# A change to a kernel

A Trainium2 kernel in Tile. Each change is traced through the code before it is run; then its result is given, and at the end why.

## The inputs

From the reference program:

~~~python
D_MODEL = 1024
BATCH = 1
SEQ = 256
DEPTH = 2
EPS = 1e-6
NEG_INF = -1e30
HEAD_DIM = 64
ATT_HEADS = 8
ATT_WIDTH = ATT_HEADS * HEAD_DIM
MOBA_BLOCK = 256
MOBA_TOPK = 3
MOBA_Q_CHUNK = 32
ROPE_THETA = 10000.0
CONV_WIDTH = 256
CONV_GROUPS = 4
CONV_KERNEL = 31
GLA_HEADS = 4
GLA_DK = 64
GLA_DV = 64
GLA_KWIDTH = GLA_HEADS * GLA_DK
GLA_VWIDTH = GLA_HEADS * GLA_DV
GLA_GATE_RANK = 16
GLA_TAU = 16.0
GLA_CHUNK = 64
MIX_WIDTH = ATT_WIDTH + CONV_WIDTH + GLA_VWIDTH
IN_WIDTH = 3 * ATT_WIDTH + 2 * CONV_WIDTH + 2 * GLA_KWIDTH + 2 * GLA_VWIDTH + GLA_GATE_RANK
D_FF = 2816
FFN_RES = 0.5
N_MOD = 9
CHUNK = 64
N_MEM = 256
Q_BLOCK = 128
NORM_EPS = 1e-6
NEG_INF_2 = -1e30
A_HEADS = 4
A_DK = 128
A_DV = 128
A_QK = A_HEADS * A_DK
A_V = A_HEADS * A_DV
SHORT_CONV = 4
B_WIDTH = 512
B_BLOCKS = 8
B_BLOCK_DIM = B_WIDTH // B_BLOCKS
B_CONV = 4
LRU_C = 8.0
C_HEADS = 4
C_DK = 64
C_DV = 2 * C_DK
D_HEADS = 4
Q_LORA = 256
KV_LORA = 128
D_NOPE = 64
D_ROPE = 32
D_DV = 128
X_HEADS = 4
def setup_inputs(seed=0):
    out = dict(first_inputs(seed))
    for name, value in second_inputs(seed + 1).items():
        if name != "x":
            out[name + "_2"] = value
    return out
def setup_inputs(seed=0):
    import zlib
    import numpy as np
    out = dict(_drawn_inputs(seed))
    spreads = {}
    factors = {'ffn1_norm': 4.182,
     'mix_norm': 3.017,
     'q_norm': 8.0,
     'k_norm': 8.0,
     'conv_b': 7.437,
     'conv_norm_g': 5.67,
     'conv_norm_b': 8.0,
     'gla_gate_b': 7.625,
     'gla_out_norm': 7.562,
     'ffn2_norm': 4.762,
     'norm_mix_2': 5.161,
     'norm_x_2': 8.0,
     'norm_mem_2': 8.0,
     'x_q_norm_2': 8.0,
     'x_k_norm_2': 8.0,
     'norm_ffn_2': 5.277,
     'ev_o_norm_2': 8.0,
     'ev_conv_b_b_2': 2.903,
     'ev_gate_a_b_2': 8.0,
     'ev_gate_x_b_2': 8.0,
     'od_c_q_norm_2': 8.0,
     'od_c_k_norm_2': 8.0,
     'od_lam_q1_2': 64.0,
     'od_lam_k1_2': 64.0,
     'od_c_sub_norm_2': 64.0,
     'od_q_lat_norm_2': 8.0,
     'od_kv_lat_norm_2': 8.0,
     'od_d_q_norm_2': 21.365,
     'od_d_k_norm_2': 8.0,
     'od_lam_q2_2': 3.559,
     'od_lam_k2_2': 3.521}
    for name, (base, spread) in spreads.items():
        noise = np.random.default_rng([zlib.crc32(name.encode()), seed]).standard_normal(out[name].shape)
        drawn = base * np.exp(spread * noise) if base else spread * noise
        out[name] = __import__('jax').numpy.asarray(drawn.astype(out[name].dtype))
    for name, factor in factors.items():
        out[name] = (out[name] * factor).astype(out[name].dtype)
    return out
~~~

## The kernel

This version passes the check below. Parts that the changes do not touch are left out, as marked.

~~~python
import math
from collections import defaultdict
from contextlib import ExitStack, contextmanager
import numpy as np
import concourse.bass as bass
import concourse.tile as tile
from concourse import mybir
F32 = mybir.dt.float32
F32R = mybir.dt.float32r
BF16 = mybir.dt.bfloat16
I32 = mybir.dt.int32
AF = mybir.ActivationFunctionType
ALU = mybir.AluOpType
AX = mybir.AxisListType
PSUM = bass.MemoryType.PSUM
P = 128
S = 256
D = 1024
NK = D // P
FF = 2816
NF = FF // P
PIECE = 8
PPT = 1
EPS = 1e-6
NEG = -1e30
EXPS, SILUS, GELUS = 6, 18, 11
TABLE_SETS = {AF.Exp: EXPS, AF.Ln: EXPS, AF.Silu: SILUS, AF.Tanh: SILUS, AF.Sin: SILUS, AF.Gelu_apprx_tanh: GELUS}
N_TILES = 550
GRAIN = 3
BANKS = {"pj": 4, "sc": 2, "ms": 2}
def _ceil(a, b):
    return -(-a // b)
def _fm(a):
    return a.reshape(-1, P).T
def _two(a):
    return np.tile(a, 2).reshape(P, 1)
def _rows(a):
    return np.tile(a.reshape(1, -1), (P, 1))
def _taps(a):
    t, c = a.shape
    return a.T.reshape(c // P, P, t).transpose(1, 0, 2).reshape(P, -1)
def _col96(a):
    out = np.zeros((P, 1), a.dtype)
    out[:96, 0] = a
    return out
COLS = (
# ... lines 47 to 63 left out
COL_AT = {}
# ... lines 65 to 68 left out
N_COLS = _at
# ... lines 70 to 116 left out
CONSTS = _constants()
def _pack_block(inp, desc, out):
    if desc is None:
        return
    name, layer, row, pieces = desc
    w = inp[name][layer]
    for to, frm, width in pieces:
        out[:, to : to + width] = w[row : row + P, frm : frm + width]
class Thread:
    def __init__(self, gen):
        self.gen, self.done, self.value = gen, False, None
    def step(self):
        try:
            next(self.gen)
        except StopIteration as e:
            self.done, self.value = True, e.value
        return self.done
class Kernel:
    def __init__(self, ctx, tc, aps):
# ... lines 136 to 140 left out
        pool = lambda name, bufs, **kw: ctx.enter_context(tc.tile_pool(name=name, bufs=bufs, **kw))
# ... lines 142 to 155 left out
    def t(self, pool, shape, dtype, tag, bufs=None):
        self.uid += 1
        kw = {} if bufs is None else {"bufs": bufs}
        return pool.tile(shape, dtype, tag=tag, name=f"{tag}_{self.uid}", **kw)
    def w(self, tag, shape=(P, S), dtype=F32, bufs=None):
        if bufs is None:
            bufs = 2
            if tuple(shape) == (P, S) and dtype == F32:
                tag, bufs = "s", self.shorts
        return self.t(self.ph, list(shape), dtype, tag, bufs)
    def spare(self, i):
        return self.t(self.hm, [P, S], F32, f"m{'hl'[i // 8]}{i % 8}")
    def bank(self, tag="ms"):
        self.live[tag] += 1
        return self.t(self.pps, [P, 512], F32, tag, BANKS[tag])
    def free(self, n=1, tag="pj"):
        self.live[tag] -= n
    def room(self, n=1, tag="pj"):
        for _ in range(200):
            if self.live[tag] + n <= BANKS[tag]:
                break
            yield
    @contextmanager
    def phase(self, name, shorts=14):
        old = self.ph
        self.live = dict.fromkeys(BANKS, 0)
        self.shorts = shorts
        with self.tc.tile_pool(name=name, bufs=1, reuse_waits="tile") as p:
            self.ph = p
            yield
        self.ph = old
    def col(self, name, i=0, n=None):
        at, width = COL_AT[name]
        return self.cols[:, at + i : at + (width if n is None else i + n)]
    def const(self, name):
        return self.cst[name]
    def load_consts(self, group, pool, dtype=None):
        values, at = CONSTS[group]
        c = self.t(pool, list(values.shape), F32, "c_" + group, 1)
        self.nc.sync.dma_start(c, self.aps["consts_" + group])
        if dtype is not None:
            b = self.t(self.cp, list(values.shape), dtype, "b_" + group)
            self.nc.vector.tensor_copy(b, c)
            c = b
        return {k: c[:, a : a + n] for k, (a, n) in at.items()}
    def order_after(self, ins, names):
        dep = mybir.DependencyInfo(mybir.DependencyClass.NoSync, mybir.DependencyReason.DATA)
        for n in names:
            self.tc.add_manual_dep(ins, n, dep, reason="table set")
    def tables(self, which):
        if which == self.table_set:
            return
        nc = self.nc
        load = mybir.InstLoadActFuncSet(name=nc.get_next_instruction_name(), act_func_set_id=which, ins=[], outs=[])
        nc.scalar.add_instruction(load)
        self.order_after(load, self.table_users or ([self.table_load] if self.table_load else []))
        self.table_set, self.table_load, self.table_users = which, load.name, []
    def act(self, out, in_, func, **kw):
        assert TABLE_SETS[func] == self.table_set, (func, self.table_set)
        ins = self.nc.scalar.activation(out, in_, func, **kw).ins
        self.order_after(ins, [self.table_load])
        self.table_users.append(ins.name)
    def hold(self, which):
        while self.table_set != which or self.switching:
            yield
        self.holds += 1
    def release(self):
        self.holds -= 1
    def switch(self, which):
        self.switching = True
        while self.holds:
            yield
        self.switching = False
        self.tables(which)
    def setup(self):
        nc, cp = self.nc, self.cp
        self.cols = self.t(cp, [P, N_COLS], F32, "cols")
        nc.sync.dma_start(self.cols, self.aps["cols"])
        self.eps = self.t(cp, [P, 1], F32, "eps")
        nc.vector.memset(self.eps, EPS)
        self.ones = self.t(cp, [P, P], F32, "ones")
        nc.vector.memset(self.ones, 1.0)
    def load_fm(self, name, pool, tag, bufs=None):
        out = []
        for k in range(NK):
            x = self.t(pool, [P, S], F32, f"{tag}{k}", bufs)
            self.nc.sync.dma_start(x, self.aps[name][k * P : (k + 1) * P])
            out.append(x)
        return out
    def _piece(self):
        nc = self.nc
        q = self.npiece % PPT
        if q == 0:
            assert self.npiece // PPT < N_TILES
            self.raw = self.t(self.rawp, [P, PPT, PIECE * P], F32, "raw")
            nc.sync.dma_start(self.raw, self.aps["wstream"][self.npiece // PPT].rearrange("p (a b) -> p a b", a=PPT))
        wh = self.t(self.wp, [P, PIECE * P], F32R, "wh")
        wl = self.t(self.wp, [P, PIECE * P], F32R, "wl")
        src = self.raw[:, q, :]
        a = nc.scalar.activation(wh, src, AF.Copy).ins
        b = nc.vector.tensor_tensor(wl, src, wh, op=ALU.subtract).ins
        if self.pins:
            self.order_after(a, self.pins[:1])
            self.order_after(b, self.pins[1:])
        self.npiece += 1
        self.ready.append((wh, wl))
    def block(self, name, layer, row, col, n=1):
        if self.nblk % PIECE + n > PIECE:
            pad = PIECE - self.nblk % PIECE
            self.order += [None] * pad
            self.nblk += pad
        i = self.nblk
        while self.npiece * PIECE < min(i + n + 2 * PIECE, N_TILES * PPT * PIECE):
            self._piece()
        for j in range(n):
            self.order.append((name, layer, row, ((0, col + j * P, P),) if isinstance(col, int) else col))
        self.nblk += n
        wh, wl = self.ready[i // PIECE]
        o = (i % PIECE) * P
        return wh[:, o : o + n * P], wl[:, o : o + n * P]
    def mm(self, out, lhsT, rhs, start=True, stop=True):
        self.nc.tensor.matmul(out, lhsT, rhs, start=start, stop=stop, skip_group_check=True)
    def mm3(self, out, a, b, start, stop):
        self.mm(out, a[0], b[0], start, False)
        self.mm(out, a[0], b[1], False, False) if a[0].shape[1] == P else self.mm(out, a[1], b[0], False, False)
        self.mm(out, a[1], b[0], False, stop) if a[0].shape[1] == P else self.mm(out, a[0], b[1], False, stop)
    def split(self, src, tag, bufs=2, pool=None):
        hi = self.t(pool or self.ph, [P, S], F32R, tag + "h", bufs)
        lo = self.t(pool or self.ph, [P, S], F32R, tag + "l", bufs)
        self.nc.scalar.activation(hi, src, AF.Copy)
        self.mark = self.nc.vector.tensor_tensor(lo, src, hi, op=ALU.subtract).ins.name
        return hi, lo
    def split_h(self, src, k):
        hi = self.t(self.xs, [P, S], F32R, f"xh{k}")
        lo = self.t(self.xs, [P, S], F32R, f"xl{k}")
        self.nc.scalar.activation(hi, src, AF.Copy)
        self.nc.vector.tensor_tensor(lo, src, hi, op=ALU.subtract)
        return hi, lo
    def weave(self, main):
        self.threads = []
        m = Thread(main)
        while not m.done or self.threads:
            if not m.done:
                m.step()
            for t in list(self.threads):
                if t.step():
                    self.threads.remove(t)
        return m.value
    def start(self, gen):
        t = Thread(gen)
        self.threads.append(t)
        return t
    def join(self, *threads):
        while not all(t.done for t in threads):
            yield
    def g_proj(self, h, name, layer, col, nk=NK, tag="pj"):
        if tag == "pj":
            yield from self.room()
        ps = self.bank(tag)[:, :S]
        for k in range(nk):
            self.mm3(ps, self.block(name, layer, k * P, col), h[k], k == 0, k == nk - 1)
            if k % GRAIN == GRAIN - 1:
                yield
        return ps
    def proj(self, *args, **kw):
        return self.whole(self.g_proj(*args, **kw))
    def whole(self, g):
        while True:
            try:
                next(g)
            except StopIteration as e:
                return e.value
    def g_proj_tok(self, h, name, layer, col, n, nk=NK):
        yield from self.room(2)
        ps = [self.bank("pj")[:, : n * P] for _ in range(2)]
        for k in range(nk):
            wh, wl = self.block(name, layer, k * P, col, n)
            for t in range(2):
                xh, xl = (a[:, t * P : (t + 1) * P] for a in h[k])
                self.mm(ps[t], xh, wh, k == 0, False)
                self.mm(ps[t], xh, wl, False, False)
                self.mm(ps[t], xl, wh, False, k == nk - 1)
                if n == 4 or t:
                    yield
        return ps
    def square(self, x, k):
        nc = self.nc
        sq = self.t(self.np, [P, S], F32, "sq", 3)
        nc.scalar.activation(sq, x, AF.Square)
        if 0 < k < NK - 2:
            s = self.t(self.np, [P, S], F32, "sqa", 2)
            nc.vector.tensor_tensor(s, self.sqs.pop(), sq, op=ALU.add)
            sq = s
        self.sqs.append(sq)
    def stats(self, out=None, units=0):
        nc = self.nc
        ps = self.bank()[:, :S]
        for n, sq in enumerate(self.sqs):
            self.mm(ps, self.ones, sq, n == 0, n == 2)
        self.sqs = []
        for _ in range(units):
            next(self.filler, None)
        self.rs = self.t(self.np, [P, S], F32, "rs", 1) if out is None else out
        self.act(self.rs, ps, AF.Ln, bias=self.eps, scale=1.0 / D)
        self.act(self.rs, self.rs, AF.Exp, scale=-0.5)
        self.pins = (self.table_users[-1],)
    def normed(self, x, k, gain, shift=None, rs=None, pool=None, tag="x"):
        nc = self.nc
        u = self.t(self.np, [P, S], F32, "u", 2)
# ... lines 365 to 389 left out
    def g_rstd(self, srcs, ones, scale, parts=slice(0, P)):
        nc = self.nc
        sqs = []
        for src, rows in srcs:
# ... lines 394 to 399 left out
        for n, sq in enumerate(sqs):
            self.mm(ss[parts], ones, sq[parts], n == 0, n == len(sqs) - 1)
        yield
        r = self.w("rs")
# ... lines 404 to 408 left out
    def g_rms2(self, srcs, gains, ones, scale, free=0):
        nc = self.nc
        sqs = []
        for src in srcs:
            sq = self.w("rsq")
            nc.scalar.activation(sq, src, AF.Square)
            sqs.append(sq)
        yield from self.hold(EXPS)
        yield
        ss = self.bank()
        for n, sq in enumerate(sqs):
            self.mm(ss[:, n * S : (n + 1) * S], ones, sq, n == 0, True)
        yield
        r = self.w("rs2", (P, 2 * S))
        self.act(r, ss, AF.Ln, bias=self.eps, scale=scale)
        self.act(r, r, AF.Exp, scale=-0.5)
        self.release()
        yield
        out = []
        for n, (src, gain) in enumerate(zip(srcs, gains)):
            o = self.w("rms")
            nc.vector.scalar_tensor_tensor(o, src, gain, r[:, n * S : (n + 1) * S], op0=ALU.mult, op1=ALU.mult)
            out.append(o)
        self.free(free)
        return out
    def g_rms(self, ps, ones, scale, gain, parts=slice(0, P), free=0):
        r = yield from self.g_rstd([(ps, parts)], ones, scale, parts)
        out = self.w("rms")
        self.nc.vector.scalar_tensor_tensor(out[parts], ps, gain, r[parts], op0=ALU.mult, op1=ALU.mult)
        self.free(free)
        return out
    def residual(self, ps, x, f, gate):
        y = x[f]
        if gate is None:
            self.nc.vector.tensor_tensor(y, ps, x[f], op=ALU.add)
        else:
            self.nc.vector.scalar_tensor_tensor(y, ps, gate[:, f : f + 1], x[f], op0=ALU.mult, op1=ALU.add)
        if not self.last:
            self.square(y, f)
        return y
    def accumulators(self):
        b = [self.bank("pj") for _ in range(4)]
        return [b[f % 4][:, (f // 4) * S : (f // 4 + 1) * S] for f in range(NK)]
    def g_out(self, o, order, name, layer, x, gate=None, units=0):
        get = lambda k: o[k].value if isinstance(o[k], Thread) else o[k]
        early, late = order[:-1], order[-1]
        acc, todo, fresh = [None] * 4, [[] for _ in range(4)], set(range(4))
        def add(b):
            if acc[b] is None:
                acc[b] = self.bank("pj")
            for k in todo[b]:
                for half in range(2):
                    self.mm3(acc[b][:, half * S : (half + 1) * S], self.block(name, layer, k * P, (b + 4 * half) * P), get(k),
                             b in fresh, False)
                    fresh.discard(b)
            todo[b] = []
        for k in early:
            if isinstance(o[k], Thread):
                yield from self.join(o[k])
            for b in range(4):
                todo[b].append(k)
                if acc[b] is not None or self.live["pj"] < BANKS["pj"]:
                    add(b)
                    yield
        for b in range(4):
            if acc[b] is None:
                yield from self.room()
                add(b)
        if isinstance(o[late], Thread):
            yield from self.join(o[late])
        for half in range(2):
            for b in range(4):
                f = b + 4 * half
                out = acc[b][:, half * S : (half + 1) * S]
                self.mm3(out, self.block(name, layer, late * P, f * P), get(late), False, True)
                self.residual(out, x, f, gate)
        self.stats(units=units)
        return x
    def ffn(self, x, wi, wo, layer, gain, shift=None, gate=None, between=None, units=0, last=False):
        nc = self.nc
        with self.phase(f"ffn{self.uid}"):
            acc, hs = None, []
            for j in range(NF):
                if j == 0:
                    h, (pa, pb) = self.whole(self.g_first(x, gain, shift, [(wi, layer, 0), (wi, layer, FF)]))
                    self.tables(SILUS)
                else:
                    pa = self.proj(h, wi, layer, j * P, tag="sc")
                    pb = self.proj(h, wi, layer, FF + j * P, tag="ms")
                sa = self.w("sa")
                self.act(sa, pa, AF.Silu)
                m = self.w("m")
                nc.vector.tensor_tensor(m, pb, sa, op=ALU.mult)
                hs.append(self.split(m, "hs", 4))
                if between is not None:
                    between(j)
                if acc is None:
                    self.live["pj"] = 0
                    acc = self.accumulators()
                if 0 < j:
                    for f in range(NK):
                        self.mm3(acc[f], self.block(wo, layer, (j - 1) * P, f * P), hs[j - 1], j == 1 and f < 4, False)
            self.tables(EXPS)
            self.last = last
            for f in range(NK):
                self.mm3(acc[f], self.block(wo, layer, (NF - 1) * P, f * P), hs[-1], False, True)
                self.residual(acc[f], x, f, gate)
            if not last:
                self.stats(units=units)
        return x
    def ada_tile(self, layer, t):
        nc = self.nc
        raw = self.t(self.adaraw, [P, D], F32, "adaraw", self.ada_bufs)
        nc.sync.dma_start(raw, self.aps["adastream"][layer * 72 + t])
        ins = nc.vector.scalar_tensor_tensor(raw, raw, 1.0, self.cact, op0=ALU.mult, op1=ALU.mult,
                                             accum_out=self.mod[layer][t // 8][:, t % 8 : t % 8 + 1]).ins
        if self.mark:
            self.order_after(ins, [self.mark])
    def ada_finish(self, layer, i):
        nc = self.nc
        m = self.mod[layer][i]
        at = COL_AT[f"ada_b{layer}"][0] + 8 * i
        nc.vector.tensor_tensor(m, m, self.cols[:, at : at + 8], op=ALU.add)
        norm = ("ffn1_norm", "mix_norm", "ffn2_norm")[i // 3]
        if i % 3 == 1:
            nc.vector.scalar_tensor_tensor(m, m, 1.0, self.col(f"{norm}{layer}"), op0=ALU.add, op1=ALU.mult)
        elif i % 3 == 2 and i != 5:
            nc.vector.tensor_scalar(m, m, 0.5, None, op0=ALU.mult)
        return m
    def make_ada(self, rows):
        for layer, i in rows:
            self.mod[layer][i] = self.t(self.adap, [P, 8], F32, f"mod{layer}_{i}")
            for t in range(8 * i, 8 * i + 8):
                self.ada_tile(layer, t)
                if t % 8 == 7:
                    self.ada_finish(layer, i)
                yield
    def g_rope_tables(self, name, inv, pool):
        nc = self.nc
# ... lines 548 to 562 left out
        for c in (c1, c2, c3):
            nc.vector.scalar_tensor_tensor(a, n, -c, a, op0=ALU.mult, op1=ALU.add)
        nc.vector.tensor_scalar(a, a, math.pi, -math.pi, op0=ALU.min, op1=ALU.max)
        yield
        sin, cos = (self.t(pool, [P, S], F32, n) for n in ("sin", "cos"))
# ... lines 568 to 589 left out
        return outs
    def g_softmax(self, heads, scale, mask, bias=None):
        nc = self.nc
        spans = [(0, P), (P, 3 * P)] if mask is not None else [(0, S), (S, 2 * S)]
        width = spans[1][1]
        scs, out = [], []
        for q, k in heads:
            sc = self.bank("sc")
            for t, (a, b) in enumerate(spans):
                self.mm(sc[:, a:b], q[:, t * P : (t + 1) * P], k[:, : b - a], t == 0, mask is None or bias is not None)
                if mask is not None and bias is None:
                    self.mm(sc[:, b - P : b], self.bf["ident"], mask, False, True)
            scs.append(sc)
            yield
        for sc in scs:
            src = sc
            if bias is not None:
                src = self.w("scb", (P, width))
                nc.vector.scalar_tensor_tensor(src, bias[0], bias[1], sc[:, :width], op0=ALU.mult, op1=ALU.add)
            mx = self.w("mx", (P, 2), bufs=6)
            for t, (a, b) in enumerate(spans):
                nc.vector.tensor_reduce(mx[:, t : t + 1], src[:, a:b], axis=AX.X, op=ALU.max, negate=True)
            nc.vector.tensor_scalar(mx, mx, scale, None, op0=ALU.mult)
            out.append((src, mx))
        yield
        res = []
        for src, mx in out:
            e = self.w("e", (P, width), bufs=self.n_e)
            sm = self.w("sm", (P, 2), bufs=6)
            for t, (a, b) in enumerate(spans):
                self.act(e[:, a:b], src[:, a:b], AF.Exp, bias=mx[:, t : t + 1], scale=scale,
                                     accum_out=sm[:, t : t + 1])
            res.append((e, sm))
        yield
        for e, sm in res:
            nc.vector.reciprocal(sm, sm)
        return res, spans
    def g_weigh(self, ps, spans, vs, po, parts=(slice(0, P),)):
        nc = self.nc
        width = spans[1][1]
        full = width == 512
        order = [(0, 0), (1, 0), (1, 1)] if not full else [(0, 0), (1, 0), (0, 1), (1, 1)]
        ptss = []
        for p in ps:
            pt = self.bank()
            for i, (t, m) in enumerate(order):
                src = p[:, spans[t][0] + m * P : spans[t][0] + (m + 1) * P]
                nc.tensor.transpose(pt[:, i * P : (i + 1) * P], src, self.const("ident"))
            pts = self.w("pts", (P, width), bufs=3)
            nc.scalar.activation(pts, pt[:, :width], AF.Copy)
            ptss.append(pts)
            yield
        po.append(self.bank()[:, :S])
        outs = [po[0][a] for a in parts]
        for v, pts, out in zip(vs, ptss, outs):
            self.mm(out, v[0], pts[:, :S], True, False)
        for v, pts, out in zip(vs, ptss, outs):
            if full:
                self.mm(out, v[1], pts[:, S:512], False, True)
            else:
                self.mm(out[:, P:S], v[1], pts[:, S : S + P], False, True)
        yield
    def g_attend(self, heads, vs, scale, mask, po, parts=(slice(0, P),)):
        res, spans = yield from self.g_softmax(heads, scale, mask)
        for e, sm in res:
            for t, (a, b) in enumerate(spans):
                self.nc.vector.tensor_scalar(e[:, a:b], e[:, a:b], sm[:, t : t + 1], None, op0=ALU.mult)
        yield
        yield from self.g_weigh([e for e, _ in res], spans, vs, po, parts)
    def mixer(self, x, l):
        with self.phase(f"mix{l}", 20):
            self.n_e = 4
            return self.weave(self.g_mixer(x, l))
    def g_mixer(self, x, l):
        nc = self.nc
        W = "mix_w_in"
        o = [None] * 8
        pad, sr = [], []
        cols = [(W, l, c + i * P) for i in range(2) for c in (1792, 1536)]
        h, ps = yield from self.g_first(x, self.mod[l][4], self.mod[l][3], cols)
        self.tables(SILUS)
        for i in range(2):
            g, a = ps[2 * i], ps[2 * i + 1]
            s = self.w("sg")
            self.act(s, g, AF.Tanh, scale=0.5)
            p = self.w("pad", (P, 30 + S))
            nc.gpsimd.memset(p[:, :30], 0.0)
            nc.vector.scalar_tensor_tensor(p[:, 30:], s, 1.0, a, op0=ALU.add, op1=ALU.mult)
            self.free(2)
            pad.append(p)
        for i in range(2):
            r = yield from self.g_proj(h, W, l, 2816 + i * P)
            s = self.w("sr", bufs=2)
            self.act(s, r, AF.Silu)
            self.free()
            sr.append(s)
        self.tables(EXPS)
        conv = self.start(self.g_conv(pad, l))
        ps = self.bank("pj")
        for k in range(NK):
            c = slice((l * NK + k) * 16, (l * NK + k + 1) * 16)
            self.mm3(ps[:16, :S], (self.smallh[:, c], self.smalll[:, c]), h[k], k == 0, k == NK - 1)
        cg = self.w("cg", bufs=1)
        nc.vector.tensor_copy(cg[:16], ps[:16, :S])
        self.free()
        gates = [self.start(self.g_gla_gate(cg, l, i)) for i in range(2)]
        pv = yield from self.g_proj_tok(h, W, l, 2560, 2)
        vt = []
        for t in range(2):
            v = self.w("cv", bufs=2)
            nc.scalar.activation(v, pv[t], AF.Copy)
            self.free()
            vt.append(v)
        for i in range(2):
            cq = yield from self.g_proj(h, W, l, 2048 + i * P)
            ck = yield from self.g_proj(h, W, l, 2304 + i * P)
            o[6 + i] = self.start(self.g_gla(cq, ck, vt, gates[i], sr[i], l, i))
        pv = yield from self.g_proj_tok(h, W, l, 1024, 4)
        va = []
        for t in range(2):
            v = self.w("va", (P, 512))
            nc.scalar.activation(v, pv[t], AF.Copy)
            self.free()
            va.append(v)
        for i in range(4):
            q = yield from self.g_proj(h, W, l, i * P)
            k = yield from self.g_proj(h, W, l, 512 + i * P)
            o[i] = self.start(self.g_pair(q, k, va, l, i))
        yield from self.join(conv)
        o[4], o[5] = conv.value
        return (yield from self.g_out(o, [6, 7, 4, 5, 0, 1, 2, 3], "mix_w_out", l, x, self.mod[l][5], units=self.units[l, 1]))
    def g_conv(self, pad, l):
        nc = self.nc
        taps = self.w("taps", (P, 62), bufs=1)
        nc.vector.tensor_scalar(taps, self.col(f"conv_w{l}"), 0.5, None, op0=ALU.mult)
        ns = []
        for i in range(2):
            tap = lambda j: taps[:, 31 * i + j : 31 * i + j + 1]
            y = self.w("cy")
            nc.vector.tensor_scalar(y, pad[i][:, :S], tap(0), self.col(f"conv_b{l}", i, 1), op0=ALU.mult, op1=ALU.add)
            for j in range(1, 31):
                nc.vector.scalar_tensor_tensor(y, pad[i][:, j : j + S], tap(j), y, op0=ALU.mult, op1=ALU.add)
                if j % 3 == 2:
                    yield
            pm = self.bank()[:, :S]
            self.mm(pm, self.const("b64"), y)
            yield
            nc.vector.tensor_tensor(y, y, pm, op=ALU.subtract)
            ns.append((yield from self.g_rms(y, self.const("b64"), 1.0, self.col(f"conv_norm_g{l}", i, 1))))
        out = []
        self.tables(SILUS)
        for i in range(2):
            s = self.w("cs")
            self.act(s, ns[i], AF.Silu, bias=self.col(f"conv_norm_b{l}", i, 1))
            ns[i] = s
        self.tables(EXPS)
        for i in range(2):
            out.append(self.split(ns[i], "ob"))
        yield
        return out
    def g_gla_gate(self, cg, l, i):
        nc = self.nc
        pz = self.bank()[:, :S]
        self.mm(pz, self.gatew[:, l * S + i * P : l * S + (i + 1) * P], cg[:16])
        yield
        gb = self.col(f"gla_gate_b{l}", i, 1)
        z = self.w("gz")
        nc.scalar.activation(z, pz, AF.Abs, bias=gb)
        mn = self.w("gmn")
        nc.vector.tensor_scalar(mn, pz, gb, 0.0, op0=ALU.add, op1=ALU.min)
        self.act(z, z, AF.Exp, scale=-1.0)
        self.act(z, z, AF.Ln, bias=1.0)
        yield
        nc.vector.tensor_tensor(mn, mn, z, op=ALU.subtract)
        G = self.w("gG")
        nc.vector.tensor_tensor_scan(G, self.const("scan"), mn, 0.0, op0=ALU.mult, op1=ALU.add)
        yield
        eG, emG, dG = self.w("geG"), self.w("gemG"), self.w("gdG")
        self.act(eG, G, AF.Exp, scale=1.0 / 16.0)
        self.act(emG, G, AF.Exp, scale=-1.0 / 16.0)
        G4 = G.rearrange("p (c t) -> p c t", c=4)
        nc.vector.tensor_tensor(dG.rearrange("p (c t) -> p c t", c=4), G4[:, :, 63:64].broadcast_to([P, 4, 64]), G4,
                                op=ALU.subtract)
        self.act(dG, dG, AF.Exp, scale=1.0 / 16.0)
        yield
        return eG, emG, dG
    def g_gla(self, cq, ck, vt, gate, sr, l, i):
        nc = self.nc
        ident = self.const("ident")
        yield from self.join(gate)
        eG, emG, dG = gate.value
        qt, kt, ke = self.w("gqt"), self.w("gkt"), self.w("gke")
        nc.vector.tensor_tensor(ke, ck, dG, op=ALU.mult)
        nc.vector.scalar_tensor_tensor(qt, cq, 0.125, eG, op0=ALU.mult, op1=ALU.mult)
        nc.vector.tensor_tensor(kt, ck, emG, op=ALU.mult)
        self.free(2)
        yield
        pk = self.bank()[:, :S]
        for t in range(2):
            nc.tensor.transpose(pk[:, t * P : (t + 1) * P], ke[:, t * P : (t + 1) * P], ident)
# ... lines 790 to 793 left out
        for hh in range(2):
# ... lines 795 to 799 left out
            A = self.w("gA")
# ... lines 801 to 831 left out
    def g_pair(self, pq, pk, va, l, i):
        b64 = self.const("b64")
        q, k = yield from self.g_rms2([pq, pk], [self.col(f"q_norm{l}"), self.col(f"k_norm{l}")], b64, 1.0, 2)
        q, k = yield from self.g_rope([q, k], *self.rope1, self.const("half"))
        r = [slice(64 * n, 64 * n + 64) for n in range(2)]
        po = []
        vs = [[va[t][:, i * P + 64 * n : i * P + 64 * n + 64] for t in range(2)] for n in range(2)]
        yield from self.g_attend([(q[a], k[a]) for a in r], vs, 0.125, self.bf["causal"], po, r)
        return self.split(po[0], "oa", 4)
# ... lines 841 to 858 left out
    def g_memory(self, l):
        self.mem = []
        for k in range(NK):
            m = self.w("memt", bufs=2)
            self.nc.sync.dma_start(m, self.aps["memT"][k * P : (k + 1) * P])
            yield
            self.mem.append(self.normed(m, k, self.col(f"norm_mem{l}"), None, self.rmem, self.hm, "m"))
            yield
    def g_filler(self):
        nc = self.nc
        W = "x_wkv_2"
# ... lines 870 to 895 left out
    def g_keys(self, l):
        for kk in self.keys:
            r = yield from self.g_rstd([(kk, slice(0, P))], self.ones, 1.0 / P)
            self.nc.vector.scalar_tensor_tensor(kk, kk, self.col(f"x_k_norm{l}"), r, op0=ALU.mult, op1=ALU.mult)
            yield
    def cross(self, x, l):
        with self.phase(f"cross{l}", 16):
            self.n_e = 3
            return self.weave(self.g_cross(x, l))
    def g_cross(self, x, l):
        ks, vs = self.keys, self.values
        if l == 0:
            self.start(self.g_memory(1))
        def head(ps, i):
            q = yield from self.g_rms(ps, self.ones, 1.0 / P, self.col(f"x_q_norm{l}"), free=1)
            po = []
            yield from self.g_attend([(q, ks[i])], [[v[:, i * P : (i + 1) * P] for v in vs]], P**-0.5, None, po)
            return self.split(po[0], "xo", 4)
        h, ps = yield from self.g_first(x, self.col(f"norm_x{l}"), None, [("x_wq_2", l, i * P) for i in range(4)])
        o = [self.start(head(p, i)) for i, p in enumerate(ps)]
        return (yield from self.g_out(o, [0, 1, 2, 3], "x_wo_2", l, x, units=self.units[2 + l, 1]))
    def g_conv4(self, ps, taps, bias, y):
        nc = self.nc
# ... lines 919 to 931 left out
    def softplus(self, out, z, shape):
        nc = self.nc
        a, u, v = self.w("spa", shape), self.w("spu", shape), self.w("spv", shape)
        nc.scalar.activation(a, z, AF.Abs)
        self.act(a, a, AF.Exp, scale=-1.0)
        nc.vector.tensor_scalar(u, a, 1.0, None, op0=ALU.add)
        self.act(v, u, AF.Ln)
        nc.vector.tensor_scalar(u, u, -1.0, None, op0=ALU.add)
        nc.vector.tensor_tensor(a, a, u, op=ALU.subtract)
        nc.vector.tensor_tensor(v, v, a, op=ALU.add)
        nc.vector.scalar_tensor_tensor(out, z, 0.0, v, op0=ALU.max, op1=ALU.add)
    def even(self, x):
        with self.phase("even", 18):
            return self.weave(self.g_even(x))
    def g_even(self, x):
        nc = self.nc
        W = "ev_w_in_2"
# ... lines 949 to 966 left out
        def short(ps, n, i):
            y = yield from self.g_conv4(ps, self.col("ev_conv_qkv", 4 * (n + i), 4), None, self.w("c4a", bufs=8))
            yield from self.hold(SILUS)
            self.act(y, y, AF.Silu)
            self.release()
            return y
        def operands(i, first=None):
            out = []
            for j, n in enumerate((0, 4, 8)):
                ps = first[j] if first else (yield from self.g_proj(h, W, 0, (n + i) * P))
                out.append(self.start(short(ps, n, i)))
            return out
        def z(i):
            ps = yield from self.g_proj(h, W, 0, 1536 + i * P)
            sz = self.spare(i)
            self.act(sz, ps, AF.Silu)
            self.free()
            return sz
        def pair(ops, i):
            yield from self.switch(SILUS)
            szs = []
            for n in range(2):
                szs.append((yield from z(i + n)))
            for n in range(2):
                yield from self.join(*ops[n])
            return [[t.value for t in ops[n]] + [szs[n]] for n in range(2)]
        def deltas(ops, i):
            yield from self.room()
            po = {"bank": self.bank("pj"), "fresh": True, "left": 2}
            for n in range(2):
                o[i + n] = self.start(self.g_delta(ops[n], gates, i + n, po))
        a = yield from operands(0, first)
        b = yield from operands(1)
        yield from self.join(gates)
        ops = yield from pair([a, b], 0)
        yield from self.switch(EXPS)
# ... lines 1003 to 1017 left out
        yield from self.switch(SILUS)
        yield from self.join(*xb)
        yield from self.switch(GELUS)
        for i in range(4):
# ... lines 1022 to 1028 left out
        for i in range(4):
            o[4 + i] = self.start(self.g_lru(xb[i].value, gel[i], lc, i))
        return (yield from self.g_out(o, [4, 5, 6, 7, 0, 1, 2, 3], "ev_w_out_2", 0, x, units=self.units[2, 0]))
    def g_gates(self, pb):
        nc = self.nc
        rows = self.w("brows", bufs=1)
# ... lines 1035 to 1075 left out
        g, _, ncum, _, _ = gates
# ... lines 1077 to 1112 left out
    def g_lru(self, gates, gel, lc, i):
# ... lines 1114 to 1119 left out
        nc.vector.scalar_tensor_tensor(a2, a2, 1.0, th, op0=ALU.add, op1=ALU.mult)
        nc.vector.tensor_scalar(a2, a2, -0.25, 2.0**-62, op0=ALU.mult, op1=ALU.max)
        yield
        self.act(a2, a2, AF.Ln)
# ... lines 1124 to 1131 left out
    def g_delta(self, ops, gates, i, pair):
# ... lines 1133 to 1141 left out
        _, beta, _, becum, kds = gates.value
# ... lines 1143 to 1151 left out
        for t, n, rows, cc in chunks:
            self.mm(pk[rows, t * 64 : t * 64 + 64], kn[:, cc], kb[:, cc], t == 0, True)
        for t, n, rows, cc in chunks:
# ... lines 1155 to 1161 left out
        NT = self.w("NT", (P, 2, 64))
# ... lines 1163 to 1180 left out
        for t, n, rows, cc in chunks:
# ... lines 1182 to 1207 left out
        for t, n, rows, cc in chunks:
# ... lines 1209 to 1221 left out
        for c, (t, n, rows, cc) in enumerate(chunks):
# ... lines 1223 to 1254 left out
    def odd(self, x):
        with self.phase("odd", 20):
            self.n_e = 6
            return self.weave(self.g_odd(x))
    def g_odd(self, x):
        nc = self.nc
        W = "od_w_in_2"
# ... lines 1262 to 1268 left out
        def kv_latent():
            kv = yield from self.g_rms(pkv, self.ones, 1.0 / P, self.col("od_kv_lat_norm"), free=1)
            return self.split(kv, "kv")
# ... lines 1272 to 1307 left out
        for t in range(2):
# ... lines 1309 to 1311 left out
            vc.append(a)
        yield from self.join(kv, ql, krot)
        kv, ql, krot = kv.value, ql.value, krot.value[0]
        yield from self.room(2)
# ... lines 1316 to 1331 left out
        for i in range(4):
# ... lines 1333 to 1342 left out
            o[i] = self.start(self.g_diff(q, k, vc, dist, lm, sub, i))
        return (yield from self.g_out(o, [4, 5, 6, 0, 1, 2, 7, 3], "od_w_out_2", 0, x, units=self.units[3, 0]))
    def g_q_latent(self, pq):
        r = yield from self.g_rstd([(p, slice(0, P)) for p in pq], self.ones, 1.0 / 256)
        out = []
        for i in range(2):
            a = self.w("qlat")
            self.nc.vector.scalar_tensor_tensor(a, pq[i], self.col("od_q_lat_norm", i, 1), r, op0=ALU.mult, op1=ALU.mult)
            out.append(self.split(a, "ql"))
            self.free()
        yield
        return out
# ... lines 1355 to 1386 left out
        slope = 2.0 ** (-8.0 * (i + 1) / 4)
        r = [slice(64 * n, 64 * n + 64) for n in range(2)]
        res, spans = yield from self.g_softmax([(q[a], k[a]) for a in r], 0.125, self.bf["chunked"], (dist, -8.0 * slope))
        (e1, s1), (e2, s2) = res
        nc.vector.tensor_scalar(s2, s2, lm, None, op0=ALU.mult)
        for t, (a, b) in enumerate(spans):
            nc.vector.tensor_scalar(e2[:, a:b], e2[:, a:b], s2[:, t : t + 1], None, op0=ALU.mult)
            nc.vector.scalar_tensor_tensor(e1[:, a:b], e1[:, a:b], s1[:, t : t + 1], e2[:, a:b],
                                           op0=ALU.mult, op1=ALU.subtract)
        yield
        po = []
        yield from self.g_weigh([e1], spans, [[a[:, i * P : (i + 1) * P] for a in vc]], po)
        on = yield from self.g_rms(po[0], self.ones, 1.0 / P, sub)
        return self.split(on, "yc", 4)
    def g_prepare(self):
        nc = self.nc
        yield from self.g_mem_stats()
        yield from self.g_memory(0)
        self.cst = self.load_consts("both", self.cp)
        self.cst.update(self.load_consts("first", self.adap))
        self.bf = self.load_consts("masks", self.ph, BF16)
        yield
        raw = self.w("smallraw", (P, 320), bufs=1)
        nc.sync.dma_start(raw, self.aps["smallw"])
        self.smallh = self.t(self.cp, [P, 320], F32R, "smallh")
        self.smalll = self.t(self.cp, [P, 320], F32R, "smalll")
        nc.scalar.activation(self.smallh, raw, AF.Copy)
        nc.vector.tensor_tensor(self.smalll, raw, self.smallh, op=ALU.subtract)
        self.gatew = self.t(self.adap, [16, 2 * S], F32, "gatew")
        nc.sync.dma_start(self.gatew, self.aps["gatew"])
        yield
        self.rope1 = yield from self.g_rope_tables("positions", self.const("inv"), self.adap)
    def g_prepare2(self):
        self.rope2 = yield from self.g_rope_tables("positions_2", self.const("inv2"), self.late)
    def run(self, stop=None):
        nc = self.nc
        self.setup()
        self.mod = [[None] * 9, [None] * 9]
        ada_ctx = ExitStack()
        self.adap = ada_ctx.enter_context(self.tc.tile_pool(name="ada", bufs=1))
        self.cact = self.t(self.adap, [P, D], F32, "cact")
        nc.sync.dma_start(self.cact, self.aps["c"].partition_broadcast(P))
        self.tables(SILUS)
        self.act(self.cact, self.cact, AF.Silu)
        self.units = defaultdict(int, {(0, 0): 2, (0, 1): 2, (0, 2): 1, (1, 0): 1, (2, 1): 3, (2, 2): 2, (3, 0): 1})
        self.filler = self.g_filler()
        x = self.load_fm("xT", self.xp, "x")
        with self.tc.tile_pool(name="ada0", bufs=1) as self.adaraw:
            self.ada_bufs = 8
            for _ in self.make_ada([(0, 0), (0, 1)]):
                pass
        self.adaraw, self.ada_bufs = self.adap, 2
        self.tables(EXPS)
        for k in range(NK):
            self.square(x[k], k)
        self.stats()
        def between(gens):
            left = [0.0] * len(gens)
            def go(j):
                for n, (gen, per) in enumerate(gens):
                    left[n] += per / (NF - 1)
                    while left[n] >= 1.0 - 1e-6 or j == NF - 1:
                        left[n] -= 1.0
                        if next(gen, self) is self:
                            break
            return go
        done = lambda name: name == stop
        for l in range(2):
            m = self.mod[l]
            rows = {0: ([(0, i) for i in range(2, 8)], [(0, 8), (1, 0), (1, 1), (1, 2)]),
                    1: ([(1, i) for i in range(3, 8)], [(1, 8)])}[l]
            gens = [[(self.make_ada(r), 8 * len(r))] for r in rows]
            if l == 0:
                gens[0].append((self.g_prepare(), 38))
            x = self.ffn(x, "ffn1_w_in", "ffn1_w_out", l, m[1], m[0], LazyGate(self, l, 2), between(gens[0]), self.units[l, 0],
                         done(f"f1_{l}"))
            if done(f"f1_{l}"):
                break
            x = self.mixer(x, l)
            if done(f"mx_{l}"):
                break
            x = self.ffn(x, "ffn2_w_in", "ffn2_w_out", l, m[7], m[6], LazyGate(self, l, 8), between(gens[1]), self.units[l, 2],
                         done(f"f2_{l}"))
            if done(f"f2_{l}"):
                break
        else:
            ada_ctx.close()
            self.late = self.ctx.enter_context(self.tc.tile_pool(name="late", bufs=1))
            self.cst.update(self.load_consts("second", self.late))
            ada_ctx = ExitStack()
            for l in range(2):
                x = self.even(x) if l == 0 else self.odd(x)
                if done(f"m2_{l}"):
                    break
                x = self.cross(x, l)
                if done(f"xa_{l}"):
                    break
                last = l == 1 or done(f"f3_{l}")
                x = self.ffn(x, "ffn_w_in_2", "ffn_w_out_2", l, self.col(f"norm_ffn{l}"), units=self.units[2 + l, 2], last=last,
                             between=None if l else between([(self.g_prepare2(), 5)]))
                if last:
                    break
        for k in range(NK):
            nc.sync.dma_start(self.aps["out_0_dram"][k * P : (k + 1) * P], x[k])
        ada_ctx.close()
class LazyGate:
    def __init__(self, kernel, layer, i):
        self.k, self.layer, self.i = kernel, layer, i
    def __getitem__(self, key):
        return self.k.mod[self.layer][self.i][key]
def build(stop=None):
    import concourse.bacc as bacc
    nc = bacc.Bacc("TRN2", target_bir_lowering=False, num_devices=1)
    shapes = {
        "wstream": ((N_TILES, P, PPT * PIECE * P), F32),
        "adastream": ((144, P, D), F32),
        "cols": ((P, N_COLS), F32),
        "c": ((D,), F32),
        "xT": ((D, S), F32),
        "memT": ((D, S), F32),
        "positions": ((S,), I32),
        "positions_2": ((S,), I32),
        "smallw": ((P, 320), F32),
        "gatew": ((16, 2 * S), F32),
        "lruw": ((P, 8 * P), F32),
    }
    shapes.update({"consts_" + g: (v.shape, F32) for g, (v, _) in CONSTS.items()})
    aps = {n: nc.dram_tensor(n, s, dt, kind="ExternalInput").ap() for n, (s, dt) in shapes.items()}
    aps["out_0_dram"] = nc.dram_tensor("out_0_dram", (D, S), F32, kind="ExternalOutput").ap()
    with tile.TileContext(nc) as tc, ExitStack() as ctx:
        k = Kernel(ctx, tc, aps)
        k.run(stop)
    return nc, k.order
def arrays(inp, order):
    inp = {n: np.asarray(a) for n, a in inp.items()}
    stream = np.zeros((N_TILES, P, PPT * PIECE * P), np.float32)
    for i, desc in enumerate(order):
        t, b = divmod(i, PPT * PIECE)
        _pack_block(inp, desc, stream[t, :, b * P : (b + 1) * P])
    ada = inp["ada_w"].transpose(0, 2, 1).reshape(144, P, D)
    small = [inp["mix_w_in"][l][:, 3072:3088].reshape(NK, P, 16).transpose(1, 0, 2).reshape(P, -1) for l in range(2)]
    small.append(inp["ev_w_in_2"][0][:, 2048:2056].reshape(NK, P, 8).transpose(1, 0, 2).reshape(P, -1))
    lru = np.zeros((P, 8, P), np.float32)
    for n, name in enumerate(("ev_gate_a_w_2", "ev_gate_x_w_2")):
        for b in range(8):
            o = 64 * (b % 2)
            lru[o : o + 64, 4 * n + b // 2, o : o + 64] = inp[name][0][b]
    return {
# ... lines 1535 to 1547 left out
def kernel(**inputs):
    from concourse.bass_utils import run_bass_kernel_spmd
    nc, order = build()
    r = run_bass_kernel_spmd(nc, [arrays(inputs, order)], core_ids=[0])
    out = np.asarray(r.results[0]["out_0_dram"])
    return np.ascontiguousarray(out.T)[None]
~~~

## The check

Each version is built for the chip and then run in the instruction-level simulator with its race detector on. The run must end, and the outputs must be finite and agree with the reference within bounds. A version can fail by a data race, a semaphore race, a deadlock, NaN or inf, wrong values, a read of memory that it has not written, or a refusal by the build. The simulator fills memory that was never written with NaN and refuses most reads of bytes that still belong to an earlier tile. Tile gives a tile its slot at its first write; tiles of one tag take their slots in the order in which the code first writes them, while other ready work may be reordered; a deadlock over slots is found when the kernel is built.

## Change 1, to the kernel above

~~~diff
--- before.py
+++ after.py
@@ -291,8 +291,8 @@
         self.nc.scalar.activation(hi, src, AF.Copy)
         self.nc.vector.tensor_tensor(lo, src, hi, op=ALU.subtract)
         return hi, lo
-    def weave(self, main):
-        self.threads = []
+    def weave(self, main, *others):
+        self.threads = [Thread(g) for g in others]
         m = Thread(main)
         while not m.done or self.threads:
             if not m.done:
@@ -656,10 +656,14 @@
                 self.nc.vector.tensor_scalar(e[:, a:b], e[:, a:b], sm[:, t : t + 1], None, op0=ALU.mult)
         yield
         yield from self.g_weigh([e for e, _ in res], spans, vs, po, parts)
-    def mixer(self, x, l):
+    def mixer(self, x, l, rows=()):
+        def spread(gen, every):
+            for _ in gen:
+                for _ in range(every):
+                    yield
         with self.phase(f"mix{l}", 20):
             self.n_e = 4
-            return self.weave(self.g_mixer(x, l))
+            return self.weave(self.g_mixer(x, l), spread(self.make_ada(rows), 60 // max(1, len(rows))))
     def g_mixer(self, x, l):
         nc = self.nc
         W = "mix_w_in"
@@ -717,7 +721,7 @@
             o[i] = self.start(self.g_pair(q, k, va, l, i))
         yield from self.join(conv)
         o[4], o[5] = conv.value
-        return (yield from self.g_out(o, [6, 7, 4, 5, 0, 1, 2, 3], "mix_w_out", l, x, self.mod[l][5], units=self.units[l, 1]))
+        return (yield from self.g_out(o, [6, 7, 4, 5, 0, 1, 2, 3], "mix_w_out", l, x, LazyGate(self, l, 5), units=self.units[l, 1]))
     def g_conv(self, pad, l):
         nc = self.nc
         taps = self.w("taps", (P, 62), bufs=1)
@@ -1453,16 +1457,16 @@
         done = lambda name: name == stop
         for l in range(2):
             m = self.mod[l]
-            rows = {0: ([(0, i) for i in range(2, 8)], [(0, 8), (1, 0), (1, 1), (1, 2)]),
-                    1: ([(1, i) for i in range(3, 8)], [(1, 8)])}[l]
-            gens = [[(self.make_ada(r), 8 * len(r))] for r in rows]
+            rows = {0: ([(0, i) for i in (2, 3, 4, 6, 7)], [(0, 5)], [(0, 8), (1, 0), (1, 1), (1, 2)]),
+                    1: ([(1, i) for i in range(3, 8)], [], [(1, 8)])}[l]
+            gens = [[(self.make_ada(r), 8 * len(r))] for r in (rows[0], rows[2])]
             if l == 0:
                 gens[0].append((self.g_prepare(), 38))
             x = self.ffn(x, "ffn1_w_in", "ffn1_w_out", l, m[1], m[0], LazyGate(self, l, 2), between(gens[0]), self.units[l, 0],
                          done(f"f1_{l}"))
             if done(f"f1_{l}"):
                 break
-            x = self.mixer(x, l)
+            x = self.mixer(x, l, rows[1])
             if done(f"mx_{l}"):
                 break
             x = self.ffn(x, "ffn2_w_in", "ffn2_w_out", l, m[7], m[6], LazyGate(self, l, 8), between(gens[1]), self.units[l, 2],
~~~

### Trace

1. The hunks, in order.
- `weave(self, main, *others)`: `self.threads` starts with one Thread per extra generator, not empty.
- `mixer(self, x, l, rows=())`: adds `spread` and passes `spread(self.make_ada(rows), 60 // max(1, len(rows)))` to `weave`. This touches the adap tags `mod0_5` and `adaraw`.
- `g_mixer`: the gate passed to `g_out` changes from `self.mod[l][5]` to `LazyGate(self, l, 5)`.
- `run`: row (0, 5) leaves the list made during ffn1 of layer 0 and becomes `rows[1]`. Layer 1 gets an empty middle list. `gens` takes `rows[0]` and `rows[2]`, and the mixer call passes `rows[1]`.

2. Does the weave change break the mixers and crosses that pass no extra generator?
`even`, `odd` and `cross` call `self.weave(g)`, so `others` is empty and `self.threads` is `[]` as before. In layer 1, `make_ada([])` ends at once, `max(1, 0)` is 1, and `spread` stops on its first step, so the thread is removed. That layer's row 5 stays in `range(3, 8)` and is made in ffn1. Layer 1 is unaffected.

3. Are the other rows still made in time?
Layer 0 ffn1 makes (0, 2), (0, 3), (0, 4), (0, 6) and (0, 7). The mixer reads `self.mod[l][4]` and `self.mod[l][3]`, both in that list. ffn2 reads 7 and 6, also in the list, and 8 through LazyGate from `rows[2]`. In `between`, `per` becomes 40 instead of 48, and the j == NF - 1 trip runs each generator to exhaustion, so all of these rows finish within the ffn. Only row 5 has moved.

4. Can `make_ada` run inside the mixer phase?
`self.adaraw, self.ada_bufs = self.adap, 2` was set before the layer loop, and adap closes only in the loop's else branch. The DMA writes an SBUF tile, and the vector op writes one column of an SBUF tile through `accum_out`. `self.cact` lives in adap and was written at the start. `order_after(ins, [self.mark])` names an instruction traced earlier. No operand is new in kind. This part closes.

5. Question: at which weave round is each tile of row 5 traced?
The loop steps main, then each thread once per round. `rows` has length 1, so `every` is 60. Round 1: `make_ada` creates `mod0_5`, runs `ada_tile(0, 40)` and yields; `spread` yields the first of its 60. Rounds 2 to 60 give the other 59. Round 61 resumes `make_ada` and traces t = 41, column 1. So column c comes at round 1 + 60c: 1, 61, 121, 181, 241, 301, 361, 421. `ada_finish(0, 5)`, which adds `ada_b0`, runs after t = 47 in round 421. (For i = 5 there is no scaling, as `i % 3 == 2 and i != 5` says.)

6. At which round does main read the gate?
The reader is `residual`: `gate[:, f : f + 1]`, called eight times with no yield between calls in the last loop of `g_out`. LazyGate returns whatever `self.k.mod[0][5]` is at that moment; it waits for nothing. The printed yields of main before that loop are as follows.
- `g_proj` yields at k = 2 and k = 5, so 2 each. The two `r` projections give 4.
- `g_proj_tok` with n = 2 yields when t is 1, giving 8.
- The two cq/ck pairs give 8.
- `g_proj_tok` with n = 4 gives 16.
- The four q/k pairs give 16.
- Apart from its joins, `g_out` yields at most 28 in the early loop: 7 values of k times 4 banks.

The sum is 80. `g_first` is left out; it makes four projections, which at the printed grain would be tens of yields, not hundreds.

7. Could waits stretch main past round 421?
`room` returns when banks come free. The pair threads free 2 banks at the end of `g_rms2`, after three printed yields. `g_gla` frees 2 after its gate, whose thread has four yields and was started before the 8 yields of `g_proj_tok`. `hold(EXPS)` waits only if the table set differs, and `g_conv` switches to SILUS and back to EXPS with no yield between. No `switch` call appears in the printed `g_mixer`.

`g_conv` has 10 yields per half in the tap loop (j = 2, 5, ..., 29), one after `pm`, a few in `g_rms`, and one at the end: about 30, running alongside main. `join(conv)` therefore adds little. The last pair needs rms, rope, softmax and weigh, about 15 to 25 rounds, much of it beside the `g_out` loop. `g_gla` and `g_rope` are partly left out, but the GLA threads start before the 32 yields of the attention projections and overlap them. Main should reach `residual` between about round 100 and round 200. Nothing printed supplies the further 200 or more rounds.

8. Check of the extremes.
If main reaches the residual loop at round 130, columns 0, 1 and 2 are traced; at round 200, columns 0 to 3. In either case columns 4 to 7 of `mod0_5` have no writer earlier in the trace, and the columns present lack the bias. Main is stepped first in a round, so even equality at 421 would come too early. The main generator and `g_out` contain no join on the ada thread. `weave` keeps stepping threads after main ends, so the remaining tiles are traced later, behind the read.

9. Does Tile repair the order?
Tile derives dependencies from accesses in the order the code makes them, so a later write becomes write-after-read and is kept behind the residual. The tile already has a slot from its column 0 write, so nothing waits for columns 4 to 7. Tag `mod0_5` is used once, with one slot in adap, so no earlier write of that tile fills those bytes. The vector op for f = 4 to 7 thus reads bytes that its tile never had written, and under the simulator's fill the gate is NaN. For f = 0 to 2 the values would be merely wrong.

10. Remaining places.
`adaraw` with two slots is written by DMA and released after its vector op, so it makes no slot cycle. No new access touches PSUM. No semaphore is written by hand.

11. Weighing.
The read of unwritten gate columns is fixed by trace order and holds on every schedule. Missing bias on the early columns would come behind it as wrong values. The hidden yields of `g_first`, `g_gla` and `g_rope` would have to total hundreds to rescue the order, which is unlikely. The forecast is a failure by a read of memory never written, with NaN as the close alternative label.

Verdict before the run: it reads memory that it has not written, or goes out of bounds (chance of passing: 7 in 100).

### Result

The version read memory that it had not written, or went out of bounds.

~~~text
RuntimeError: Attempt to read data for sbuf tensor mod0_5_561_2908 (id: 509) accessed memory that's uninitialized
~~~

## Trying a fix

Steps 5 to 9 found it: the message's `mod0_5` is the gate tile read with columns unwritten (561, 2908 and id 509 only identify it). The repair needs all eight columns and `ada_finish` traced before `g_out`: a join guarantees that, and spacing per tile keeps the work spread.

~~~diff
--- before.py
+++ after.py
@@ -294,4 +294,5 @@
     def weave(self, main, *others):
         self.threads = [Thread(g) for g in others]
+        self.others = list(self.threads)
         m = Thread(main)
         while not m.done or self.threads:
@@ -664,5 +665,5 @@
         with self.phase(f"mix{l}", 20):
             self.n_e = 4
-            return self.weave(self.g_mixer(x, l), spread(self.make_ada(rows), 60 // max(1, len(rows))))
+            return self.weave(self.g_mixer(x, l), spread(self.make_ada(rows), 60 // max(1, 8 * len(rows))))
     def g_mixer(self, x, l):
         nc = self.nc
@@ -720,5 +721,5 @@
             k = yield from self.g_proj(h, W, l, 512 + i * P)
             o[i] = self.start(self.g_pair(q, k, va, l, i))
-        yield from self.join(conv)
+        yield from self.join(conv, *self.others)
         o[4], o[5] = conv.value
         return (yield from self.g_out(o, [6, 7, 4, 5, 0, 1, 2, 3], "mix_w_out", l, x, LazyGate(self, l, 5), units=self.units[l, 1]))
~~~

With 7 rounds per tile, column 7 and the bias come at round 50 and the thread ends by round 57. The join puts them before every residual read, whatever the left-out yields. Layer 1's thread ends at once. No tile is added; the two `adaraw` slots wait only on earlier instructions, so a slot cycle is unlikely. The remaining risk is scheduling beside the mixer's own vector work. Chance of passing: 90 in 100.

The patched version passed the check.

The run confirms that the order and the patch's cost in slots pass the check, not on a chip, where it was not run. It cures the fault: the join guarantees the order. The try's need "before `g_out`" is stricter than the rule: within `g_out`, only `residual` reads the gate. Spacing was not tested alone; likely the join then finds the thread done. Given up is spread beyond round 50 and the tracing of any of row 5 between the steps of `g_out`.

## Why change 1 failed

The rule is that no byte of an SBUF tile may be read by a vector op before a write of it in the order of the code, and a lazy lookup waits for nothing. The first half comes from the message and the stated check, the second from the code of `LazyGate`. The message names no instruction; of the printed readers of the tile, `ada_finish` reads it after all eight column writes, which leaves `residual`.

Before the change, row (0, 5) was made during ffn1, which `between` drains at `j == NF - 1`. By the code a chip would be harmed too: the gate would be stale bytes or lack its bias (not run).

The trace in hindsight. The forecast was right. Steps 5, 6 and 8 decided it, and they hold: the pacing in rounds, the missing join, and the columns without a writer.

Two uses of "only" are too strong, without effect on the verdict. In step 7, `hold` also waits on `self.switching`. In step 4, adap closes also by the last `ada_ctx.close()` of `run` when the loop breaks. In step 6, four projections at the printed grain give 8 yields, not tens, also without effect on the verdict.

Steps 6 and 7 rested on left-out `g_first`, `g_gla` and `g_rope`, and the 100 to 200 rounds were an estimate. The result bears out that main arrived before the last column was written, not at which round.

To carry over. When work is moved into a cooperatively stepped thread and its result is fetched through a lazy lookup, check that every byte the reader takes has its last needed write traced before the read. A join on that thread guarantees it; a pacing count gives it only where the rounds of both sides, counted in full, put the write first.
